# A change to a kernel

A Trainium2 kernel in Tile. Each change is traced through the code before it is run; then its result is given, and at the end why.

## The inputs

From the reference program:

~~~python
D_MODEL = 1024
BATCH = 1
SEQ = 256
DEPTH = 1
CHUNK = 64
D_POOL = D_MODEL // 2
POOL_WINDOWS = (2, 4, 8, 16)
POOL_GROUPS = len(POOL_WINDOWS)
POOL_GROUP_DIM = D_POOL // POOL_GROUPS
D_CONV = D_MODEL // 2
CONV_WIDTH = 3
D_IN = D_POOL + 3 * D_CONV + 2 * D_MODEL
N_KEYS = 128
N_EXPERTS = N_KEYS * N_KEYS
PEER_HEADS = 8
PEER_QUERY_DIM = 256
PEER_HALF = PEER_QUERY_DIM // 2
PEER_TOPK = 16
PEER_TOKEN_BLOCK = 128
RMS_EPS = 1e-6
DEPTH_2 = 2
N_A_LAYERS = DEPTH_2 // 2
N_B_LAYERS = DEPTH_2 - N_A_LAYERS
MEM_LEN = 256
MEM_HEADS = 4
MEM_HEAD_DIM = 64
MEM_W = MEM_HEADS * MEM_HEAD_DIM
MIX_W = D_MODEL
MAIN_W = MIX_W - MEM_W
GLA_HEADS = 4
GLA_DV = MAIN_W // GLA_HEADS
GLA_DK = GLA_DV // 2
GLA_RANK = 16
GLA_GATE_NORM = 16.0
GLA_CHUNK = 16
NSA_HEADS = 12
NSA_GROUPS = 4
NSA_HEAD_DIM = MAIN_W // NSA_HEADS
NSA_REP = NSA_HEADS // NSA_GROUPS
CMP_BLOCK = 32
CMP_STRIDE = 16
CMP_HIDDEN = 128
SEL_BLOCK = 64
SEL_TOPK = 16
WINDOW = 512
Q_BLOCK = 64
REL_BUCKETS = 32
def setup_inputs(seed=0):
    out = dict(first_inputs(seed))
    for name, value in second_inputs(seed + 1).items():
        if name != "x":
            out[name + "_2"] = value
    return out
def setup_inputs(seed=0):
    import zlib
    import numpy as np
    out = dict(_drawn_inputs(seed))
    spreads = {}
    factors = {'pool_scale': 3.101,
     'norm_mix_2': 5.157,
     'norm_mem_2': 8.0,
     'norm_ffn_2': 4.96,
     'conv_b_2': 8.0,
     'gla_b_gate_2': 8.0,
     'gla_out_norm_2': 8.0,
     'kv_norm_2': 8.0,
     'cmp_pos_2': 20.031,
     'cmp_b1_2': 200.0,
     'cmp_b2_2': 200.0,
     'final_norm_2': 22.917,
     'rel_bias_2': 3.903}
    for name, (base, spread) in spreads.items():
        noise = np.random.default_rng([zlib.crc32(name.encode()), seed]).standard_normal(out[name].shape)
        drawn = base * np.exp(spread * noise) if base else spread * noise
        out[name] = jnp.asarray(drawn.astype(out[name].dtype))
    for name, factor in factors.items():
        out[name] = (out[name] * factor).astype(out[name].dtype)
    return out
~~~

## The kernel

This version passes the check below. Parts that the changes do not touch are left out, as marked.

~~~python
import numpy as np
from contextlib import ExitStack
import concourse.bass as bass
import concourse.tile as tile
from concourse import mybir
from concourse.masks import make_identity
F32 = mybir.dt.float32
F32R = mybir.dt.float32r
U32 = mybir.dt.uint32
AF = mybir.ActivationFunctionType
OP = mybir.AluOpType
AX = mybir.AxisListType
# ... lines 13 to 23 left out
def bucket(d):
    d = np.maximum(d, 0)
    big = 16 + (np.log(np.maximum(d, 1).astype(np.float32) / np.float32(16))
                / np.float32(np.log(8.0)) * np.float32(16)).astype(np.int32)
    return np.where(d < 16, d, np.minimum(big, 31))
# ... lines 29 to 47 left out
def layout(I):
    I = {k: np.asarray(v) for k, v in I.items()}
# ... lines 50 to 96 left out
    P["nsa_q"] = cols(qp)
    P["nsa_g"] = cols(z[:, 768:804], 36)
    P["nsa_mq"] = cols(z[:, 804:])
    z = I["w_kv_shared_2"].reshape(1024, 6, 256)
    P["kv_f"] = cols(np.concatenate([z[:, 0], z[:, 1], z[:, 2], z[:, 4]], 1))
    P["kv_t"] = np.concatenate([z[:, 3], z[:, 5]], 1).reshape(4, 2, 128, 512).transpose(0, 2, 1, 3).reshape(4, 128, 1024)
# ... lines 103 to 130 left out
def operand(pool, n=2, tag=None, bufs=None):
    def make(nm):
        return [pool.tile([128, 4, T], F32R, name=nm, tag=tag or nm, bufs=bufs) for _ in range(n)]
    return Pair(make("xh"), make("xl"))
class Flow:
    def __init__(self, k, srcs):
        self.k, self.srcs = k, srcs
        self.raw, self.hl, self.c = [], [], 0
# ... lines 139 to 141 left out
            raw = self.k.wr.tile([128, 1024], F32, name="raw")
# ... lines 143 to 145 left out
    def high(self, n):
        while len(self.hl) < min(n, len(self.srcs)):
# ... lines 148 to 150 left out
            hi = self.k.wh.tile([128, 1024], F32R, name="whi", bufs=4)
# ... lines 152 to 173 left out
    def pe(self, d, *fs):
        self.mms.setdefault(self.t + d, []).extend(fs)
# ... lines 176 to 219 left out
    def chain(self, d, *fs):
        for i, f in enumerate(fs):
            self.at(d + i, f)
class K:
    def __init__(self, ctx, tc, A, srcs):
        self.ctx, self.tc, self.nc, self.A = ctx, tc, tc.nc, A
        nc = self.nc
        self.const = ctx.enter_context(tc.tile_pool(name="const", bufs=1, side="left"))
        self.wr = ctx.enter_context(tc.tile_pool(name="wr", bufs=3, side="left"))
        self.wh = ctx.enter_context(tc.tile_pool(name="wh", bufs=3, side="left"))
        self.xop = ctx.enter_context(tc.tile_pool(name="xop", bufs=2, side="left"))
        self.ps = ctx.enter_context(tc.tile_pool(name="ps", bufs=4, space=PSUM))
        self.pa = ctx.enter_context(tc.tile_pool(name="pa", bufs=1, space=PSUM))
# ... lines 233 to 244 left out
        self.flow = Flow(self, srcs)
# ... lines 246 to 249 left out
        return self.ps.tile(shape, F32, name="bank")
# ... lines 251 to 257 left out
    def unit(self, out, X, n=128, part=slice(0, 8), order=range(8)):
# ... lines 259 to 264 left out
    def linear(self, X, then, n=128, m=2, order=range(8)):
        ps = self.bank([128, 2, T])
        for i in range(m):
            self.flow.tick(self.unit(ps[0:n, i], X, n, order=order), *([lambda: then(ps)] if i == m - 1 else []))
    def halved(self, X, then, n=128, m=2):
        ps = self.bank([128, 2, T])
        for i in range(m):
            one, two = (self.unit(ps[0:n, i], X, n, slice(j, j + 4)) for j in (0, 4))
            self.flow.halves(one, two, *([lambda: then(ps)] if i == m - 1 else []))
# ... lines 274 to 297 left out
        ps = self.bank([128, 2, T])
# ... lines 299 to 304 left out
        ps = self.bank([128, 4, 128])
# ... lines 306 to 308 left out
    def take_x(self):
        self.xs = ExitStack()
        self.xp = self.xs.enter_context(self.tc.tile_pool(name="xres", bufs=1, side="left"))
# ... lines 312 to 330 left out
class Enter:
    def __init__(self, k, x, pool, X=None, gain=None):
        self.k, self.x, self.X, self.gain = k, x, X, gain
# ... lines 334 to 369 left out
    def project(self, Y, order=range(8)):
        for i in range(4):
            self.k.linear(Y, lambda ps, i=i: self.piece(i, ps), order=order)
# ... lines 373 to 377 left out
def block1(k, x):
    tc, nc, A, flow = k.tc, k.nc, k.A, k.flow
    with ExitStack() as st:
        p = st.enter_context(tc.tile_pool(name="b1", bufs=1, side="right"))
        w = st.enter_context(tc.tile_pool(name="b1w", bufs=2, side="right"))
        X = operand(k.xop)
# ... lines 384 to 415 left out
        rb = bc(r, 2)
        W0 = 16
        def zpool(i):
            return lambda ps: nc.vector.tensor_mul(zp[:, i:i + 2, W0:], ps, rb)
        for i in (0, 2):
            k.linear(X, zpool(i))
# ... lines 422 to 445 left out
        def conv_in(i):
            return lambda ps: nc.vector.tensor_mul(up[:, i:i + 2, 2:], ps, rb)
        for i in (0, 2):
            k.linear(X, conv_in(i))
# ... lines 450 to 456 left out
        def gate_in(i):
            def f(ps):
                t = w.tile([128, 2, T], F32, name="tv")
                nc.vector.tensor_mul(t, ps, rb)
# ... lines 461 to 465 left out
        for i in (0, 2):
            k.linear(X, gate_in(i))
        ch = operand(p, 1, "ch", 2)
        def conv_out(i):
            def f(ps):
                t = w.tile([128, 2, T], F32, name="tv")
                nc.vector.tensor_mul(t, ps, rb)
# ... lines 473 to 476 left out
        for i in (0, 2):
            k.linear(X, conv_out(i))
        ga = p.tile([128, 8, T], F32, name="ga")
        gb = p.tile([128, 8, T], F32, name="gb")
        def sig(g, i):
            def f(ps):
                s = slice(i, i + 2)
                nc.vector.tensor_mul(g[:, s], ps, rb)
                flow.at(0, lambda: nc.scalar.activation(g[:, s], g[:, s], AF.Sigmoid))
            return f
        for g in (ga, gb):
            for i in range(0, 8, 2):
                k.linear(X, sig(g, i))
# ... lines 490 to 526 left out
def peer(k, x, acc):
    tc, nc, A = k.tc, k.nc, k.A
    S = k.flow
    with ExitStack() as st:
        s12 = ExitStack()
        pA = st.enter_context(tc.tile_pool(name="pA", bufs=4, side="right"))
        p1 = s12.enter_context(tc.tile_pool(name="pe1", bufs=1, side="right"))
        p2 = s12.enter_context(tc.tile_pool(name="pe2", bufs=2, side="right"))
        qs = pA.tile([128, 8192], F32, name="A")
# ... lines 536 to 538 left out
        st_ = pA.tile([128, 8192], F32, name="A")
        sc = st_[:, 0:4096].rearrange("p (a b c) -> p a b c", a=2, b=16)
        tmp = st_[:, 4096:].rearrange("p (a b t) -> p a b t", a=2, b=8)
        X = operand(k.xop)
# ... lines 543 to 548 left out
        po = ohs.enter_context(tc.tile_pool(name="oh", bufs=8, side="left"))
# ... lines 550 to 601 left out
        def weigh():
# ... lines 603 to 608 left out
            def two():
# ... lines 610 to 613 left out
                def turn_():
                    for a in range(2):
                        for i, t in enumerate((sel[:, a, 0], sel[:, a, 1], g[:, 8 * a:8 * a + 8])):
# ... lines 617 to 629 left out
        def gate(t0):
            o2 = po.tile([128, GT, 128], F32, name="o2", bufs=2)
# ... lines 632 to 666 left out
                act.append(pA.tile([128, 32, T], F32, name="A"))
# ... lines 668 to 701 left out
        ps = None
# ... lines 703 to 764 left out
        mem = Mem(k, k.xp)
# ... lines 766 to 771 left out
        for i in range(127):
            if i % 4 == 1 and i + 3 < 128:
                S.at(0, lambda i=i: split(i + 3))
            if i == 36:
                mt = pA.tile([128, 8192], F32, name="A")
                part = lambda n: mt[:, n * 2048:(n + 1) * 2048].rearrange("p (a t) -> p a t", a=8)
                S.at(0, lambda: mem.load(part(0)))
            if 44 <= i < 48:
                S.at(0, lambda i=i: mem.square(part(1), i - 44))
            if i == 52:
                S.at(0, lambda: mem.stat(part(1)))
            if i == 68:
                M = mem.operand(pA, "A", 8192)
            if 70 <= i < 86 and i % 2 == 0:
                S.at(0, lambda i=i: mem.split(0, M, (i - 70) // 2))
# ... lines 787 to 791 left out
        mem.keys(0, M)
        mem.values(0, M)
        la.first()
        return xt, mem, la
def mem_sources(A, i):
    return [A[f"w_mk{i}"][b] for b in range(2)] + [A[f"w_mv{i}"][b] for b in range(2)]
class Mem:
    def __init__(self, k, pool):
        self.k = k
        self.r = pool.tile([128, T], F32, name="memr")
        self.rT = pool.tile([128, 2], F32, name="memrT")
        self.kT = [pool.tile([128, 2, T], F32, name=f"kT{i}") for i in range(2)]
        self.v = [pool.tile([128, 2, T], F32, name=f"mv{i}") for i in range(2)]
    def load(self, x):
        self.x = x
        self.k.nc.gpsimd.dma_start(x, self.k.A["memT"])
    def square(self, sq, i):
        self.k.nc.scalar.activation(sq[:, 2 * i:2 * i + 2], self.x[:, 2 * i:2 * i + 2], AF.Square)
    def stat(self, sq):
        self.k.fold(sq)
        self.k.statistics(sq[:, 0], self.r, rT=self.rT)
    def operand(self, pool, tag, n):
        t = pool.tile([128, n], F32R, name="M", tag=tag)
        h = [t[:, i * 1024:(i + 1) * 1024].rearrange("p (a t) -> p a t", a=4) for i in range(4)]
        return Pair(h[0:2], h[2:4])
    def split(self, i, M, j):
        self.k.split_scaled(M.hi(j), M.lo(j), self.x[:, j], self.k.v(f"norm_mem_2{i}", j))
    def keys(self, i, M):
        k = self.k
        k.linear(M, lambda ps: k.nc.vector.tensor_mul(self.kT[i], ps, bc(self.r, 2)))
    def values(self, i, M):
        k = self.k
        ps = k.bank([128, 2, T])
        for b in range(2):
            def f(hi, lo, b=b):
                for kt in range(4):
                    s = slice(kt * 256, (kt + 1) * 256)
                    for m in range(2):
                        c = slice(m * 128, (m + 1) * 128)
                        kk = 4 * b + kt
                        k.mm3(ps[:, m], M.hi(kk)[:, c], M.lo(kk)[:, c], hi[:, s], lo[:, s], kk == 0 and m == 0, kk == 7, skip=True)
            k.flow.tick(f)
        def out():
            for m in range(2):
                k.nc.scalar.activation(self.v[i][:, m], ps[:, m], AF.Copy, scale=self.rT[:, m:m + 1])
        k.flow.at(0, out)
class MemAttend:
    def __init__(self, k, p, mq, mem, i, Y, tag):
        nc = k.nc
        self.k, self.p, self.mq, self.Y = k, p, mq, Y
        self.kb = p.tile([128, 2, 2, T], F32, name="kb", tag=tag, bufs=2)
        self.vp = p.tile([128, 2, 4, 128], F32, name="vp", tag=tag, bufs=2)
        nc.gpsimd.memset(self.kb, 0.0)
        nc.gpsimd.memset(self.vp, 0.0)
        for j in range(2):
            c = slice(64 * j, 64 * j + 64)
            nc.gpsimd.tensor_copy(self.kb[c, :, j], mem.kT[i][c])
# ... lines 849 to 857 stand in the diff
        i = 2 * a + b
        ps = k.bank([128, 2, T])
        nc.tensor.matmul(ps, self.mq[:, b, ta], self.kb[:, b], start=True, stop=True)
        pr = self.p.tile([128, 2, T], F32, name="mp", bufs=2)
        pT = self.p.tile([128, 2, 2, 128], F32, name="mpT", bufs=2)
        mx, sm = self.mx[:, i], self.sm[:, i]
        def ex():
            nc.vector.tensor_reduce(mx, ps, axis=AX.X, op=OP.max, negate=True)
            nc.vector.tensor_scalar(mx, mx, 0.125, None, op0=OP.mult)
            for j in range(2):
                nc.scalar.activation(pr[:, j], ps[:, j], AF.Exp, bias=mx[:, j:j + 1], scale=0.125, accum_out=sm[:, j:j + 1])
            flow.at(0, scale)
        def scale():
            nc.vector.reciprocal(sm, sm)
            for j in range(2):
                nc.vector.tensor_scalar(pr[:, j], pr[:, j], sm[:, j:j + 1], None, op0=OP.mult)
            flow.now(turns)
        def turns():
            pt = k.bank([128, 2, 2, 128])
            for j in range(2):
                for m in range(2):
                    nc.tensor.transpose(pt[:, j, m], pr[:, j, m * 128:(m + 1) * 128], k.ident)
            def out():
                nc.scalar.activation(pT, pt, AF.Copy)
                flow.now(product)
            flow.at(0, out)
        def product():
            o = k.bank([128, 512])[:, 0:128]
            for j in range(2):
                for m in range(2):
                    nc.tensor.matmul(o, self.vp[:, m, 2 * b + j], pT[:, j, m], start=j + m == 0, stop=j + m == 2)
            flow.at(0, lambda: k.split(self.Y().hi(6 + b)[:, ta], self.Y().lo(6 + b)[:, ta], o))
        flow.at(0, ex)
def turn(k, X, main, i):
    nc = k.nc
    ps = k.bank([128, 2, T])
    for j in range(2):
        for a in range(2):
            nc.tensor.transpose(ps[:, j, a * 128:(a + 1) * 128], main[:, a, (i + j) * 128:(i + j + 1) * 128], k.ident)
    return lambda: k.split(X.hi2(i), X.lo2(i), ps)
def layer_a_sources(A):
    s = [A["gla_q0"][0]] + [A["gla_q"][i] for i in range(3)] + [A["gla_k"][i] for i in range(4)]
    s += [A["gla_v"][i] for i in range(8)] + [A["gla_mq"][i] for i in range(2)] + [A["gla_g"][i] for i in range(8)]
    return s + mem_sources(A, 1) + [A["w_o0"][i] for i in range(8)]
LV = (5, 6, 8, 10, 12, 14, 15, 16)
LQ = (6, 7, 9, 11, 13, 15, 16, 18)
LK = (6, 7, 9, 11, 13, 15, 17, 19)
LG = ((6, 7), (7, 8), (8, 9), (10, 11), (12, 13), (14, 15), (16, 17), (18, 18), (19,))
LO = 20
class PrepA:
    def __init__(self, k, acc, sq, tmp):
        nc, flow = k.nc, k.flow
# ... lines 910 to 915 left out
        self.X = operand(k.xop)
# ... lines 917 to 938 left out
    def means(self):
        k = self.k
        self.ps = k.bank([128, 2, T])
        for i, s in enumerate((self.sq[:, 0], self.s2[:, 0])):
# ... lines 943 to 950 left out
def layer_a(k, x, mem, prep):
    tc, nc, A, flow = k.tc, k.nc, k.A, k.flow
    X = prep.X
    with ExitStack() as st:
        p = st.enter_context(tc.tile_pool(name="la", bufs=1, side="right"))
# ... lines 956 to 959 left out
        E = [p.tile([128, 4, T], F32, name="E", bufs=8) for i in range(8)]
# ... lines 961 to 964 left out
        mq = p.tile([128, 2, T], F32, name="mq")
# ... lines 966 to 969 left out
        on = p.tile([128, 192], F32, name="on")
# ... lines 971 to 992 left out
        flow.at(4, lambda: mem.load(work))
# ... lines 994 to 1051 left out
        ssq = p.tile([128, 2, 4], F32, name="ssq")
        junk = p.tile([128, 192], F32, name="junk", bufs=2)
        def outputs(a):
            pss = [k.bank([128, 512]) for b in range(2)]
            o = [pss[h // 2][:, (h % 2) * 192:(h % 2 + 1) * 192] for h in range(4)]
            for h in range(4):
                c = slice(h * 192, (h + 1) * 192)
                if a == 1:
                    nc.tensor.matmul(o[h], S[2][:, h], v[:, 0, c], start=True, stop=False)
                nc.tensor.matmul(o[h], S[a][:, h], v[:, a, c], start=a == 0, stop=True)
            def sums():
                for h in range(4):
                    j = p.tile([128, 192], F32, name="junk", bufs=2)
                    nc.scalar.activation(j, o[h], AF.Square, accum_out=ssq[:, a, h:h + 1])
                k.rstd(ssq[:, a], ssq[:, a], 1.0 / 192)
            def scale():
                for h in range(4):
                    nc.vector.scalar_tensor_tensor(main[:, a, h * 192:(h + 1) * 192], o[h], ssq[:, a, h:h + 1], on, op0=OP.mult, op1=OP.mult)
                if a == 0:
                    flow.now(lambda: outputs(1))
            flow.at(0, sums)
            flow.at(1, scale)
        flow.pe(LO, lambda: outputs(0))
        for l, d in enumerate(LV):
            flow.at(d, lambda l=l: level(l))
        for l, d in enumerate(LQ):
            flow.at(d, lambda l=l: times_q(l))
        for l, d in enumerate(LK):
            flow.at(d, lambda l=l: times_k(l))
        for l, d in enumerate(LG):
            for a, t in enumerate(d):
                flow.pe(t, lambda l=l - 1, a=a + (l == 8): gram(l, a))
        flow.at(1, low_rank)
        flow.at(1, lambda: heads(q, rq, 0)(prep.q01))
        flow.tick(k.unit(prep.q23[0:96, 1], X, 96), lambda: heads(q, rq, 2)(prep.q23))
        k.linear(X, heads(kk, r, 0), 96)
        k.linear(X, heads(kk, r, 2), 96)
        def tokens(t, func, then=None):
            acc = k.accs([128, 512])
            acc = [[acc[2 * a + b][:, 0:384] for b in range(2)] for a in range(2)]
            def out():
                for a in range(2):
                    for b in range(2):
                        nc.scalar.activation(t[:, a, b * 384:(b + 1) * 384], acc[a][b], func, scale=rT[:, a:a + 1])
                if then:
                    then()
            k.token_major(acc, X, 768, 384, out)
        tokens(v, AF.Copy)
        box = {}
        def Y():
            if "Y" not in box:
                box["Y"] = operand(p, 2, "E", 8)
# ... lines 1104 to 1110 stand in the diff
        def finish():
            for a in range(2):
                nc.vector.tensor_mul(main[:, a], main[:, a], g[:, a])
            flow.now(lambda: turns((0, 2)))
            flow.pe(0, lambda: turns((4,)))
        def turns(js):
            for j in js:
                flow.at(0, turn(k, Y(), main, j))
        tokens(g, AF.Silu, lambda: flow.at(0, finish))
        mem.keys(1, M)
        mem.values(1, M)
        X = operand(k.xop)
        Enter(k, x, p, X, "norm_ffn_20").project(Y())
        flow.tick()
        return X
def ffn_sources(A, i):
    s = []
    for j in range(25):
        if j < 22:
            s += [A[f"w_up{i}"][j], A[f"w_up{i}"][22 + j]]
        if j >= 3:
            s.append(A[f"w_dn{i}"][j - 3])
    return s
def ffn(k, x, X, li, out=None, extra=None):
    tc, nc, A, flow = k.tc, k.nc, k.A, k.flow
    with ExitStack() as st:
        p = st.enter_context(tc.tile_pool(name="ff", bufs=1, side="right"))
        w = st.enter_context(tc.tile_pool(name="ffw", bufs=3, side="right"))
        rb = bc(k.r, 2)
        us = [p.tile([128, 2, 2 + T], F32, name=f"u{i}") for i in range(3)]
        for u in us:
            nc.gpsimd.memset(u[:, :, 0:2], 0.0)
        acc = k.accs([128, 2, T])
        k.statistics(k.sum[:, 0], k.r)
        if extra:
            extra(p)
        if out is not None:
            fn = p.tile([128, 1024], F32, name="fn")
            nc.gpsimd.dma_start(fn, A["fnorm"].to_broadcast([128, 1024]))
            accb = [[acc[2 * a + b].rearrange("p a t -> p (a t)") for b in range(2)] for a in range(2)]
            def residual(a):
                for j in range(8):
                    nc.tensor.matmul(accb[a][j // 4][:, (j % 4) * 128:(j % 4 + 1) * 128], x[:, j, a * 128:(a + 1) * 128], k.ident,
                                     start=j % 4 == 0, stop=False, skip_group_check=True)
            flow.at(0, lambda: residual(0))
            flow.at(1, lambda: residual(1))
        F = {}
        junk = p.tile([128, 1], F32, name="junk")
        def up(j):
            def product(ps):
                u = us[j % 3]
                if j == 21:
                    for b in range(2):
                        nc.vector.tensor_mul(u[:, b, 2:], ps[:, b], k.r)
                else:
                    nc.vector.tensor_mul(u[:, :, 2:], ps, rb)
                c = w.tile([128, 2, T], F32, name="c")
                def first():
                    for b in range(2):
                        i = 22 * b + j
                        nc.scalar.activation(c[:, b], u[:, b, 0:T], AF.Identity, bias=k.v(f"conv_b_2{li}", i), scale=k.v(f"conv_w_2{li}0", i))
                def taps():
                    for t in (1, 2):
                        for b in range(2):
                            nc.vector.scalar_tensor_tensor(c[:, b], u[:, b, t:T + t], k.v(f"conv_w_2{li}{t}", 22 * b + j), c[:, b], op0=OP.mult, op1=OP.add)
                def gate():
                    nc.scalar.activation(c[:, 0], c[:, 0], AF.Silu)
                    nc.vector.tensor_mul(c[:, 0], c[:, 0], c[:, 1])
                def cut():
                    F[j] = w.tile([128, T], F32R, name="fh", bufs=5), w.tile([128, T], F32R, name="fl", bufs=5)
                    k.split(*F[j], c[:, 0])
                if j < 21:
                    flow.chain(0, first, taps, gate, cut)
                else:
                    for s in (first, taps, gate, cut):
                        s()
                    nc.scalar.activation(junk, k.eps, AF.Sqrt)
            k.linear(X, product if j < 21 else lambda ps: flow.late(-1, lambda: product(ps)))
        def down(js, ws):
            if out is None:
                for n in range(8):
                    s = slice(n * 128, (n + 1) * 128)
                    for j, (hi, lo) in zip(js, ws):
                        k.mm3(acc[n // 2][:, n % 2], hi[:, s], lo[:, s], *F[j], j == 0 and n % 2 == 0, j == 21, skip=True)
                return
            for a in range(2):
                c = slice(a * 128, (a + 1) * 128)
                for j, (hi, lo) in zip(js, ws):
                    for b in range(2):
                        s = slice(b * 512, (b + 1) * 512)
                        k.mm3(accb[a][b], F[j][0][:, c], F[j][1][:, c], hi[:, s], lo[:, s], False, j == 21, skip=True)
        for j in range(23):
            if j < 22:
                up(j)
            if j >= 3:
                flow.tick(lambda hi, lo: down([j - 3], [(hi, lo)]))
        flow.both(lambda *ws: down([20, 21], ws))
        if out is None:
            return acc
        for a in range(2):
            s2 = p.tile([128, 4], F32, name="s2", bufs=2)
            y = p.tile([128, 2, 512], F32, name="y", bufs=2)
            for b in range(2):
                nc.scalar.activation(y[:, b], accb[a][b], AF.Square, accum_out=s2[:, b:b + 1])
            nc.vector.tensor_add(s2[:, 2:3], s2[:, 0:1], s2[:, 1:2])
            k.rstd(s2[:, 3:4], s2[:, 2:3], 1.0 / D)
# ... lines 1217 to 1229 stand in the diff
    def __init__(self, k, p, dr):
        self.k = k
        self.bias = p.tile([128, 12, 256], F32, name="bias")
        self.bcm = p.tile([128, 2, 3, 4, 32], F32, name="bcm")
        self.cm = p.tile([128, 2, 32], F32, name="cm")
        self.Fd = dr.tile([12, 384], F32, name="Fd")
        self.Gd = dr.tile([512, 12], F32, name="Gd")
    def start(self, p):
        k, nc, A = self.k, self.k.nc, self.k.A
        self.ce = p.tile([33, 896], F32, name="ce")
        self.tb = p.tile([33, 12], F32, name="tb")
        self.flip = p.tile([128, 128], F32, name="flip")
        self.F = p.tile([12, 384], F32, name="F")
        self.hk = p.tile([128, 12, 256], F32, name="hk")
        self.G = p.tile([128, 4, 12], F32, name="G")
        self.hc = p.tile([128, 2, 15, 12], F32, name="hc")
        nc.gpsimd.dma_start(self.ce, A["c_e"])
        nc.gpsimd.memset(self.tb, 1.0)
        nc.gpsimd.dma_start(self.tb[0:32], A["rel"])
        nc.gpsimd.dma_start(self.flip, A["c_flip"])
        nc.gpsimd.dma_start(self.cm.rearrange("p a n -> p (a n)"), A["c_cmask"])
        nc.gpsimd.memset(self.bcm, -1.0e30)
        k.flow.pe(6, self.table)
        k.flow.pe(8, self.coarse)
        for i in range(6):
            k.flow.pe(40 + 2 * i, lambda i=i: self.flips(i))
    def table(self):
        k, nc = self.k, self.k.nc
        ps = k.bank([128, 512])
        nc.tensor.matmul(ps[0:12, 0:384], self.tb, self.ce[:, 0:384], start=True, stop=True)
        def out():
            nc.scalar.activation(self.F, ps[0:12, 0:384], AF.Copy)
            nc.gpsimd.dma_start(self.Fd, self.F)
            fa = self.Fd[:]
            nc.gpsimd.dma_start(self.hk, bass.AP(tensor=fa.tensor, offset=fa.offset, ap=[[1, 128], [384, 12], [1, 256]]))
        k.flow.at(0, out)
    def flips(self, i):
        k, nc = self.k, self.k.nc
        ps = k.bank([128, 2, T])
        for j in range(2):
            nc.tensor.matmul(ps[:, j], self.flip, self.hk[:, 2 * i + j], start=True, stop=True)
        k.flow.at(0, lambda: nc.scalar.activation(self.bias[:, 2 * i:2 * i + 2], ps, AF.Copy))
    def coarse(self):
        k, nc = self.k, self.k.nc
        ps = k.bank([128, 512])
        for m in range(4):
            s = slice(384 + m * 128, 384 + (m + 1) * 128)
            nc.tensor.matmul(ps[:, m * 12:(m + 1) * 12], self.ce[:, s], self.tb, start=True, stop=True)
        def out():
            nc.scalar.activation(self.G, ps[:, 0:48].rearrange("p (m h) -> p m h", m=4), AF.Copy)
            nc.gpsimd.dma_start(self.Gd.rearrange("(m p) h -> p m h", p=128), self.G)
            ga = self.Gd[:]
            for a in range(2):
                nc.gpsimd.dma_start(self.hc[:, a], bass.AP(tensor=ga.tensor, offset=ga.offset + (1 + 128 * a) * 12, ap=[[12, 128], [192, 15], [1, 12]]))
                v = self.hc[:, a].rearrange("p n (u v r) -> p r u v n", u=2, v=2)
                for rr in range(3):
                    nc.gpsimd.tensor_copy(self.bcm[:, a, rr].rearrange("p (v u) n -> p u v n", v=2)[:, :, :, 0:15], v[:, rr])
        k.flow.at(0, out)
def layer_b(k, x, acc, mem, sta):
    tc, nc, A, flow = k.tc, k.nc, k.A, k.flow
    with ExitStack() as st:
        p = st.enter_context(tc.tile_pool(name="lb", bufs=1, side="right"))
        X = operand(k.xop)
        Z = operand(p, 2, "Z", 4)
        en = Enter(k, x, p, X, "kv_norm_2")
        r, rq = k.r, p.tile([128, T], F32, name="rq")
        rT = p.tile([128, 2], F32, name="rT")
        rb = bc(r, 2)
        for i in range(4):
            en.absorb(i, acc[i])
            en.gains(i)
            if i:
                en.lows(i - 1)
        en.lows(3)
        flow.finish()
        for i in range(4):
            en.square(i)
            en.add(i)
        k.statistics(k.sum[:, 0], r, more=[lambda: nc.vector.tensor_scalar(rq, r, 0.125, None, op0=OP.mult)], rT=rT)
        for j in range(8):
            flow.late(1 + j // 2, lambda j=j: k.split_scaled(Z.hi(j), Z.lo(j), x[:, j], k.v("norm_mix_21", j)))
        w1 = [p.tile([128, 16, 128], F32, name="w1", tag="big", bufs=2) for i in range(2)]
        cp = [p.tile([128, 16], F32, name=f"cp{i}") for i in range(2)]
        w2k = p.tile([128, 128], F32, name="w2k")
        b2k = p.tile([128, 1], F32, name="b2k")
        w2v = p.tile([128, 64], F32, name="w2v")
        b2v = p.tile([128, 64], F32, name="b2v")
        for i in range(2):
            nc.gpsimd.dma_start(w1[i].rearrange("p a b -> p (a b)"), A[f"cmp_w1{i}"])
            nc.gpsimd.dma_start(cp[i], A[f"cmp_pos{i}"])
        nc.gpsimd.dma_start(w2k, A["cmp_w2k"])
        nc.gpsimd.dma_start(b2k, A["cmp_b2k"])
        nc.gpsimd.dma_start(w2v, A["cmp_w2v"])
        nc.gpsimd.dma_start(b2v, A["cmp_b2v"].to_broadcast([128, 64]))
        kcb = p.tile([128, 2, 2, 32], F32, name="kcb")
        nc.gpsimd.memset(kcb, 0.0)
        vbd = p.tile([128, 4, 64], F32, name="vbd")
        nc.gpsimd.memset(vbd, 0.0)
        fl = p.tile([128, 16, 4, 16], F32, name="fl")
        hd = p.tile([128, 2, 4, 32], F32, name="hd")
        he = p.tile([128, 4, 16], F32, name="he")
        nc.gpsimd.memset(fl, 0.0)
        nc.gpsimd.memset(hd, 0.0)
        kc2 = [p.tile([128, 2, T], F32, name=f"kc{i}") for i in range(2)]
        pr = p.tile([128, 4, T], F32, name="pr")
        def compress(i):
            for h in range(2):
                s = kc2[i][64 * h:64 * h + 64]
                nc.gpsimd.dma_start(pr[0:64, h::2], s)
                nc.gpsimd.dma_start(pr[64:128, h::2, 0:T - 1], s[:, :, 1:])
            def position():
                src = pr.rearrange("p g (n c s) -> p c g n s", c=8, s=2)
                for j in range(2):
                    c = slice(8 * j, 8 * j + 8)
                    blk = src[:, :, :, 14 + j::-1, 0] if j == 0 else src[:, :, :, 15:0:-1, 0]
                    nc.vector.tensor_tensor(fl[:, c, :, 0:15], blk, cp[i][:, c, None, None].to_broadcast([128, 8, 4, 15]), op=OP.add)
                flow.pe(0, first)
            def first():
                ps = k.bank([128, 512])
                for c in range(16):
                    nc.tensor.matmul(ps[:, 0:64], w1[i][:, c], fl[:, c].rearrange("p g n -> p (g n)"), start=c == 0, stop=c == 15)
                def hidden():
                    nc.scalar.activation(hd[:, i, :, 0:16], ps[:, 0:64].rearrange("p (g n) -> p g n", g=4), AF.Silu,
                                         bias=k.v(f"cmp_b1_2{i}", 0), scale=1.0)
                    flow.now(second)
                flow.at(0, hidden)
            def second():
                ps = k.bank([128, 512])
                hf = hd[:, i].rearrange("p g n -> p (g n)")
                if i == 0:
                    nc.tensor.matmul(ps[:, 0:128], w2k, hf, start=True, stop=True)
                    def out():
                        for u in range(2):
                            c = slice(64 * u, 64 * u + 64)
                            v = ps[c, 0:128].rearrange("p (v u n) -> p u v n", v=2, u=2)[:, u]
                            nc.vector.tensor_scalar(kcb[c, :, u], v, b2k[c], None, op0=OP.add)
                    flow.at(0, out)
                else:
                    nc.tensor.matmul(ps[:, 0:64], hf, w2v, start=True, stop=True)
                    def out():
                        for g in range(4):
                            s = slice(32 * g, 32 * g + 32)
                            nc.vector.tensor_add(vbd[s, g], ps[s, 0:64], b2v[s])
                    flow.at(0, out)
            flow.at(1, position)
# ... lines 1375 to 1385 left out
        mq = p.tile([128, 2, T], F32, name="mq")
# ... lines 1387 to 1412 left out
        def arrived(i, n=1):
            left[i] = left.get(i, 0) + n
            if left[i] == 6:
                flow.at(0, lambda: k.split(Y().hi(i), Y().lo(i), st2[i // 2][0][:, i % 2]))
        def group(a, br, i):
            n = 128 * (a + 1)
            ta = slice(a * 128, (a + 1) * 128)
            vi, rr = i // 3, i % 3
            ps = k.bank([128, 2, n])
            nc.tensor.matmul(ps, q[:, i, ta], kb[br - 1][:, vi, :, 0:n], start=True, stop=True)
            sc = p.tile([128, 512], F32, name="sc", bufs=4)
            scv = sc[:, 0:2 * n].rearrange("p (h n) -> p h n", h=2)
            mx = p.tile([128, 2], F32, name="mx", bufs=3)
            sm = sums[:, br - 1, a, i]
            def add():
                nc.vector.tensor_tensor(scv, ps, sta.bias.rearrange("p (u i) t -> p u i t", u=2)[:, :, i, 256 - n:], op=OP.add)
                nc.vector.tensor_reduce(mx, scv, axis=AX.X, op=OP.max, negate=True)
            def ex():
                for u in range(2):
                    nc.scalar.activation(scv[:, u], scv[:, u], AF.Exp, bias=mx[:, u:u + 1], scale=1.0, accum_out=sm[:, u:u + 1])
            def scale():
                nc.vector.reciprocal(sm, sm)
                nc.vector.tensor_tensor(sm, sm, gv[:, a, br, vi, rr], op=OP.mult)
                for u in range(2):
                    nc.vector.tensor_scalar(scv[:, u], scv[:, u], sm[:, u:u + 1], None, op0=OP.mult)
                flow.now(turns)
            def turns():
                pt = k.bank([128, 2, n])
                for u in range(2):
                    for m in range(a + 1):
                        cc = slice(m * 128, (m + 1) * 128)
                        nc.tensor.transpose(pt[:, u, cc], scv[:, u, cc], k.ident)
                def out():
                    pT = p.tile([128, 512], F32, name="pT", bufs=2)
                    pv = pT[:, 0:2 * n].rearrange("p (h n) -> p h n", h=2)
                    nc.scalar.activation(pv, pt, AF.Copy)
                    flow.now(lambda: product(pv))
                flow.at(0, out)
            def product(pv):
                for u in range(2):
                    for m in range(a + 1):
                        accumulate(i, a, vp[br - 1][:, m, 2 * vi + u], pv[:, u, m * 128:(m + 1) * 128])
                arrived(i)
            flow.chain(0, add, ex, scale)
        def compressed(a):
            ta = slice(a * 128, (a + 1) * 128)
            ps = k.bank([128, 6, 2, 32])
            for i in range(6):
                nc.tensor.matmul(ps[:, i], q[:, i, ta], kcb[:, i // 3], start=True, stop=True)
            pc = p.tile([128, 3, 4, 32], F32, name="pc", bufs=2)
            mx = p.tile([128, 3, 4], F32, name="cmx", bufs=2)
            sm = p.tile([128, 3, 4], F32, name="csm", bufs=2)
            pT = p.tile([128, 3, 128], F32, name="pcT", bufs=2)
            def add():
                for vi in range(2):
                    s = slice(2 * vi, 2 * vi + 2)
                    nc.vector.tensor_add(pc[:, :, s], ps[:, 3 * vi:3 * vi + 3], sta.bcm[:, a, :, s])
                nc.vector.reduce_max(mx, pc, axis=AX.X)
                nc.vector.tensor_tensor(pc, pc, mx[:, :, :, None].to_broadcast([128, 3, 4, 32]), op=OP.subtract)
            def ex():
                nc.scalar.activation(pc, pc, AF.Exp)
            def mask():
                nc.vector.tensor_mul(pc.rearrange("p r g n -> p (r g) n"), pc.rearrange("p r g n -> p (r g) n"), bc(sta.cm[:, a], 12))
                nc.vector.reduce_sum(sm, pc, axis=AX.X)
                nc.vector.tensor_scalar(sm, sm, 1e-30, None, op0=OP.max)
                nc.vector.reciprocal(sm, sm)
                for vi in range(2):
                    s = sm[:, :, 2 * vi:2 * vi + 2]
                    nc.vector.tensor_tensor(s, s, gv[:, a, 0, vi], op=OP.mult)
                nc.vector.tensor_tensor(pc, pc, sm[:, :, :, None].to_broadcast([128, 3, 4, 32]), op=OP.mult)
                flow.now(turns)
            def turns():
                pt = k.bank([128, 4, 128])
                for rr in range(3):
                    nc.tensor.transpose(pt[:, rr], pc[:, rr].rearrange("p g n -> p (g n)"), k.ident)
                def out():
                    nc.scalar.activation(pT, pt[:, 0:3], AF.Copy)
                    flow.now(product)
                flow.at(0, out)
            def product():
                for i in range(6):
                    accumulate(i, a, vbd[:, 2 * (i // 3):2 * (i // 3) + 2].rearrange("p g d -> p (g d)"), pT[:, i % 3])
                    arrived(i)
            flow.chain(0, add, ex, mask)
        gs = p.tile([36, T], F32, name="gs")
        def gates(ps):
            nc.vector.tensor_mul(gs, ps[0:36, 0], r[0:36])
            nc.scalar.activation(gs, gs, AF.Exp, scale=-1.0)
            nc.vector.tensor_scalar(gs, gs, 1.0, None, op0=OP.add)
            nc.vector.reciprocal(gs, gs)
            flow.now(gates_turn)
        def gates_turn():
            ps = k.bank([128, 2, T])
            for a in range(2):
                nc.tensor.transpose(ps[:, a, 0:36], gs[:, a * 128:(a + 1) * 128], k.ident[0:36, 0:36])
            flow.at(0, lambda: nc.vector.tensor_copy(gt, ps[:, :, 0:36]))
# ... lines 1509 to 1516 stand in the diff
            for i, d in enumerate(ds):
                flow.pe(d, lambda br=br, a=a, i=i: group(a, br, i))
        for a in range(2):
            flow.pe(COMP + a, lambda a=a: compressed(a))
# ... lines 1521 to 1535 stand in the diff
        flow.tick()
        return X
def whole(tc, A, out):
    with ExitStack() as ctx:
        srcs = block1_sources(A) + peer_sources(A) + mem_sources(A, 0) + layer_a_sources(A)
        srcs += ffn_sources(A, 0) + layer_b_sources(A) + ffn_sources(A, 1)
        with tc.manual_schedule():
            k = K(ctx, tc, A, srcs)
            x = k.take_x()
            acc = block1(k, x)
            x, mem, prep = peer(k, x, acc)
            X = layer_a(k, x, mem, prep)
            with tc.tile_pool(name="sta", bufs=1, side="right") as ps, tc.tile_pool(name="std", bufs=1, space=bass.MemoryType.DRAM) as pd:
                sta = Static(k, ps, pd)
                acc = ffn(k, x, X, 0, None, sta.start)
                X = layer_b(k, x, acc, mem, sta)
            ffn(k, x, X, 1, out)
            assert k.flow.done()
            k.xs.close()
def kernel(**inputs):
    import concourse.bacc as bacc
    from concourse.bass_utils import run_bass_kernel_spmd
    nc = bacc.Bacc("TRN2", target_bir_lowering=False, num_devices=1)
    arrays, A = {}, {}
    for name, a in layout(inputs).items():
        arrays[f"in_{name}_dram"] = a
        A[name] = nc.dram_tensor(f"in_{name}_dram", a.shape, mybir.dt.from_np(a.dtype), kind="ExternalInput").ap()
    out = nc.dram_tensor("out_0_dram", (T, D), F32, kind="ExternalOutput").ap()
    with tile.TileContext(nc) as tc:
        whole(tc, A, out)
    r = run_bass_kernel_spmd(nc, [arrays], core_ids=[0])
    return r.results[0]["out_0_dram"].reshape(1, T, D)
~~~

## The check

Each version is built for the chip and then run in the instruction-level simulator with its race detector on. The run must end, and the outputs must be finite and agree with the reference within bounds. A version can fail by a data race, a semaphore race, a deadlock, NaN or inf, wrong values, a read of memory that it has not written, or a refusal by the build. The simulator fills memory that was never written with NaN and refuses most reads of bytes that still belong to an earlier tile. Tile gives a tile its slot at its first write; tiles of one tag take their slots in the order in which the code first writes them, while other ready work may be reordered; a deadlock over slots is found when the kernel is built.

## Change 1, to the kernel above

~~~diff
--- before.py
+++ after.py
@@ -849,9 +849,9 @@
             nc.gpsimd.tensor_copy(self.vp[:, :, j::2, c], mem.v[i].rearrange("p m (h d) -> p m h d", h=4)[:, :, j::2])
         self.sm = p.tile([128, 4, 2], F32, name="msum")
         self.mx = p.tile([128, 4, 2], F32, name="mmx")
-    def start(self, d, gap=1):
-        for i in range(4):
-            self.k.flow.pe(d + gap * i, lambda i=i: self.group(i // 2, i % 2))
+    def start(self, ds):
+        for i, d in enumerate(ds):
+            self.k.flow.pe(d, lambda i=i: self.group(i // 2, i % 2))
     def group(self, a, b):
         k, nc, flow = self.k, self.k.nc, self.k.flow
         ta = slice(a * 128, (a + 1) * 128)
@@ -1104,7 +1104,7 @@
             return box["Y"]
         ma = MemAttend(k, p, mq, mem, 0, Y, "kv")
         k.linear(X, lambda ps: nc.vector.tensor_mul(mq, ps, bc(r, 2)))
-        ma.start(1, 2)
+        ma.start(range(1, 9, 2))
         M = operand(p, 2, "E", 8)
         for j in range(8):
             flow.at(j, lambda j=j: mem.split(1, M, j))
@@ -1217,13 +1217,13 @@
             for b in range(2):
                 nc.vector.scalar_tensor_tensor(y[:, b], accb[a][b], s2[:, 3:4], fn[:, b * 512:(b + 1) * 512], op0=OP.mult, op1=OP.mult)
                 nc.sync.dma_start(out[a * 128:(a + 1) * 128, b * 512:(b + 1) * 512], y[:, b])
-PAIRS = {(1, 0): range(0, 12, 2), (1, 1): range(1, 12, 2), (2, 1): range(14, 26, 2), (2, 0): range(15, 26, 2)}
-COMP = 12
-MEMB = (17, 2)
-LASTB = 31
+PAIRS = {(1, 0): range(0, 12, 2), (1, 1): range(1, 12, 2), (2, 1): range(12, 24, 2), (2, 0): range(13, 24, 2)}
+COMP = 25
+MEMB = (24, 27, 28, 29)
+LASTB = 34
 def layer_b_sources(A):
-    s = [A["kv_f"][i] for i in (4, 5)] + [A["kv_t"][i] for i in range(4)] + [A["kv_f"][i] for i in range(4)]
-    s += [A["nsa_g"][0]] + [A["nsa_q"][i] for i in range(6)] + [A["kv_f"][i] for i in (6, 7)]
+    s = [A["kv_f"][i] for i in (4, 5)] + [A["kv_t"][i] for i in range(4)] + [A["nsa_g"][0]]
+    s += [A["nsa_q"][i] for i in range(6)] + [A["kv_f"][i] for i in (6, 7, 0, 1, 2, 3)]
     s += [A["nsa_mq"][i] for i in range(2)]
     return s + [A["w_o1"][i] for i in range(8)]
 class Static:
@@ -1509,8 +1509,6 @@
         k.linear(X, keys(kb[0]))
         av = [k.pa.tile([128, 512], F32, name=f"acc{2 + i}") for i in range(2)]
         k.token_major([[av[0]], [av[1]]], X, 512, 512, values)
-        for i in range(2):
-            k.linear(X, lambda ps, i=i: (nc.vector.tensor_mul(kc2[i], ps, rb), compress(i)))
         k.linear(Z, gates, 36, 1)
         k.linear(Z, lambda ps: nc.vector.tensor_mul(q[:, 0:2], ps, bc(rq, 2)))
         for (br, a), ds in PAIRS.items():
@@ -1521,15 +1519,17 @@
         for i in (2, 4):
             k.halved(Z, lambda ps, i=i: nc.vector.tensor_mul(q[:, i:i + 2], ps, bc(rq, 2)))
         k.halved(X, keys(kb[1]))
+        for i in range(2):
+            k.halved(X, lambda ps, i=i: (nc.vector.tensor_mul(kc2[i], ps, rb), compress(i)))
         box = {}
         def Y():
             if "Y" not in box:
                 box["Y"] = operand(p, 2, "Z", 4)
             return box["Y"]
         ma = MemAttend(k, p, mq, mem, 1, Y, "big")
-        ma.start(MEMB[0] - 12, MEMB[1])
+        ma.start([d - 20 for d in MEMB])
         k.halved(Z, lambda ps: nc.vector.tensor_mul(mq, ps, rb))
-        for i in range(LASTB - 16):
+        for i in range(LASTB - 24):
             flow.tick()
         X = operand(k.xop)
         Enter(k, x, p, X, "norm_ffn_21").project(Y(), (6, 7, 0, 1, 2, 3, 4, 5))
~~~

### Trace

1. Hunks in order.
 - `MemAttend.start` takes a list of ticks instead of a start and a gap.
 - `layer_a` passes `range(1, 9, 2)`.
 - `PAIRS`, `COMP`, `MEMB`, `LASTB` get new ticks. The source order moves `nsa_g` and `nsa_q` ahead of `kv_f` 0..3, which now follow `kv_f` 6, 7.
 - The two `kc2`/`compress` projections leave their place before `gates`. They return as `halved` calls after `keys(kb[1])`, directly before `MemAttend(k, p, mq, mem, 1, Y, "big")`. Touched: `kc2`, `pr`, `fl`, `hd`, `kcb`, `vbd`, `w1` (tag "big", bufs=2), and the `bank` ring of four.
 - `ma.start` subtracts 20, and the idle tick count is `LASTB - 24`.

2. Layer A. `start(1, 2)` gave ticks 1, 3, 5, 7, and `range(1, 9, 2)` gives 1, 3, 5, 7 with four items. `enumerate` supplies i = 0..3, and `lambda i=i` binds it. This hunk leaves behaviour unchanged.

3. Do the weights still meet their consumers? New list: `kv_f` 4, 5; `kv_t` 0..3; `nsa_g`; `nsa_q` 0..5; `kv_f` 6, 7; 0..3; `nsa_mq` 0, 1; `w_o1`. Consumers: `keys(kb[0])` two, `token_major` four, gates one, q[0:2] two, q[2:4] and q[4:6] four, `keys(kb[1])` two, `kc2[0]` two (0, 1), `kc2[1]` two (2, 3), mq two, then project. The two lists agree item by item.

4. Tick arithmetic. A `halved` with m=2 makes four half ticks. The old three calls made 12, matching `MEMB[0] - 12`. The new five make 20, matching `d - 20`. The mq projection adds four, so 24, matching `LASTB - 24` = 10 idle ticks, and project starts at 34. These constants agree.

5. Are q and keys ready? (1,0) i=2 is at tick 4, right after q[2:4] fills ticks 0..3, and i=4 is at 8 after ticks 4..7. These zero margins were already there. The new zero margins are (2,1) i=0 at 12 after `keys(kb[1])` on 8..11, and memory group 0 at 24 after mq on 20..23. They have the same form as q[2:4] at 4, provided `keys` writes at once. Its body is left out.

6. Is the compressed branch ready for `COMP` = 25? `compress(1)` is called at the end of tick 19 or the start of 20. `flow.at(1, position)` puts position near 22, `first` follows near 23, then `hidden` and `second` near 24, and `out` near 25. `compressed(0)` at 25 reads `kcb` and `vbd` after that. `pr` and `fl` are shared by i=0 and i=1, now four ticks apart instead of two, so `position(0)` and `first(0)` are emitted before `compress(1)` rewrites them.

7. Ends. Each `left[i]` reaches 6 from two branches times two halves plus two compressed calls. The last is `compressed(1)` at 26, with product near 29 and split near 30. Memory group 3 at 29 runs ex, scale/turns, out/product and split, near 32 or 33. Project at 34 reads Y 6, 7 first, so this fits. `mp` with bufs=2: group 29 writes its `pr` near 30, while group 27's transposes are emitted near 29, so a slot is released. The `start` and `stop` flags in `accumulate` are left out. The first-touch order of ticks 0..11 is unchanged.

8. Y takes tag "Z", bufs=4. The last Z reader is the mq projection at 20..23, and the first Y write follows group 24, near 27. The slots are released by earlier work, so that reuse closes.

9. Another reused tag is "big". `w1 = [p.tile(..., tag="big", bufs=2) for i in range(2)]` fills both slots. `MemAttend.__init__` creates `kb` and `vp` with `tag=tag, bufs=2` and immediately executes `nc.gpsimd.memset(self.kb, 0.0)` and `nc.gpsimd.memset(self.vp, 0.0)`, not through `flow.at`. `kb` needs one `w1` slot and `vp` the other. Which `w1` reads have been emitted by then?
 - Before the change, `compress(1)` was called before gates, q and twelve half ticks, so `first` for both i was long emitted.
 - Now `first(0)` is emitted near tick 19, so `kb` gets the slot of `w1[0]`. `w1[1]` is read only in `first` for i=1, near tick 23, which is after the constructor at tick 20.

10. So `memset(self.vp)` precedes the last reader of the slot it needs. Does that close into a cycle? `first(1)` needs `fl`, written by `position`, which needs `pr`. `pr` is filled by `nc.gpsimd.dma_start(pr[0:64, h::2], s)`, issued from the same queue as the memset. If `compress(1)` is emitted at the start of the next tick, its DMAs stand behind `memset(self.vp)` on GpSimd. The memset waits for the matmuls on `w1[1]`, which wait for `position`, which waits for DMAs behind the memset. The Trainium skill, in its DMA page, says the issuing sequencer performs the waits, and its PSUM page calls the GpSimd queue strict FIFO. That ring cannot open.

11. If instead the callback of `halved` runs inside its last half tick, the DMAs precede the memset. The runtime chain is then open: GpSimd stalls while VectorE and TensorE finish `first(1)`. The slot request still comes before its release in written order, under `tc.manual_schedule()`. Only a scheduler that passes the blocked memset and issues TensorE work written later gets through. The bodies of `tick` and `halves` are left out, so which case holds cannot be read. `flow.late(-1, lambda: product(ps))` inside a projection callback, and the use of `flow.now` from `at` work to reach the same tick's matmuls, fit a callback run at the head of the next tick.

12. Correction to the margin in step 6: those ticks assume `position(1)` can run. Under the ring of step 10 nothing after tick 20 on that path completes.

13. Weighing. Sources, tick counts, Y slots and end margins hold. The serious fault is the "big" tag: the constructor claims the slot of `w1[1]` before `first(1)` has been written out. It forms a closed wait if the callback is deferred, or if manual order binds slot allocation. A smaller risk is a hidden deferral in `keys`, which would give a read ahead of its write at tick 12. The forecast is a slot deadlock found at build, with a pass possible if callbacks run at once and the blocked memset may be overtaken.

Verdict before the run: it deadlocks (chance of passing: 36 in 100).

### Result

The version deadlocked.

~~~text
DeadlockException: Deadlock detected!
Tile vp_17294 (needed by I-17296, InstMemset from kernel.py::845) is waiting for a slot of tag 'big' of pool 'lb' (bufs=2); all of that tag's slots are held by kb_17293, w1_16275.
Tile raw_17751 (needed by I-17752, InstDMACopy from kernel.py::144) is waiting for a slot of tag 'raw' (without tag= or offset=, a tile's tag is its name) of pool 'wr' (bufs=3); all of that tag's slots are held by raw_17304, raw_17386, raw_17721.
Tile bank_17445 (needed by I-17446, InstMatmult from kernel.py::1422) is waiting for a slot of tag 'bank' (without tag= or offset=, a tile's tag is its name) of pool 'ps' (bufs=4); all of that tag's slots are held by bank_17303, bank_17371, bank_17412, bank_17416.
If the tiles on a line above must be live at the same time, raise bufs= for their tag or give some of them another tag.
  line 1564, in kernel: with tile.TileContext(nc) as tc:
~~~

## Trying a fix

Steps 9 and 10 found it: I-17296 at line 845 is `memset(self.vp)`, with `vp_17294` refused because `kb_17293` and `w1_16275` hold both "big" slots. The `raw` and `bank` lines likely follow. One cure is that the constructor comes after `compress(1)` has issued its DMAs and `first` has read `w1[1]`.

~~~diff
--- before.py
+++ after.py
@@ -1527,7 +1527,7 @@
                 box["Y"] = operand(p, 2, "Z", 4)
             return box["Y"]
+        k.halved(Z, lambda ps: nc.vector.tensor_mul(mq, ps, rb))
         ma = MemAttend(k, p, mq, mem, 1, Y, "big")
-        ma.start([d - 20 for d in MEMB])
-        k.halved(Z, lambda ps: nc.vector.tensor_mul(mq, ps, rb))
+        ma.start([d - 24 for d in MEMB])
         for i in range(LASTB - 24):
             flow.tick()
~~~

Four more half ticks pass before the constructor, enough to write out the DMAs of `compress(1)`, `position` and `first`, so `memset(self.vp)` waits only on earlier work. `d - 24` keeps groups at 24, 27, 28 and 29, with first offset 0, as `PAIRS` already uses. The new risk is that group 0 reads `kb` directly after its writes, which Tile orders. A bank shortage or late `mq` callback hidden by the first fault remains possible. Chance of passing: 82 in 100.

The patched version passed the check.

The run confirms that moving the constructor behind the `mq` projection cures the fault; the patched version was not run on a chip. All the change's ticks stay. It gives up the four half ticks in which `kb` and `vp` could be filled before group 0. The pass shows that four are enough; why they are rests on the left-out bodies of `tick` and `halves`. More slots for tag `big` would be another place, space permitting.

## Why change 1 failed

The rule that decides is the slot rule stated under the check: a tile needs a free slot at its first write. The reads that free the slot must therefore be able to run ahead of that write, and here they could not.

In the original kernel `compress(1)` stood before `gates`, the `q` projections and `keys(kb[1])`, so the `w1` reads came before the constructor.

On a chip. The build stops while the instructions are being ordered, so no program exists and nothing reaches a chip.

The trace in hindsight. Steps 9 and 10 decided it, and they hold; step 10's ring was one of two cases left open.

The recount agrees: 20 half ticks before mq, 24 after it, 10 idle ticks, project at 34, six arrivals per `i`.

Step 11's doubt rested on the left-out bodies of `tick` and `halves`. The result settles that the blocked memset does not get its slot. The patched version does not settle when the callback runs, since its constructor comes four half ticks later. Step 13's smaller risk, a hidden deferral in `keys`, rested on left-out lines. The patched version leaves `keys` and the tick of (2,1) i=0 alone and passes, so that risk did not show in the simulator.

To carry over. When a change moves the last readers of a tile later, or the next tile's first write earlier, list every tile sharing its tag and check that those readers can run without waiting for that write or for work that must follow it, especially when a constructor's memset runs immediately while the readers are deferred through a flow queue.
